# A change to a kernel

A Trainium2 kernel in raw Bass. Each change is traced through the code before it is run; then its result is given, and at the end why.

## The inputs

From the reference program:

~~~python
D_MODEL = 1024
BATCH = 1
SEQ = 256
DEPTH = 1
N_HEADS = 16
HEAD_DIM = 64
ATTN_WIDTH = N_HEADS * HEAD_DIM
MOBA_BLOCK = 256
MOBA_TOPK = 3
Q_CHUNK = 16
SSD_EXPAND = 2
D_INNER = SSD_EXPAND * D_MODEL
SSD_HEAD_DIM = 64
SSD_HEADS = D_INNER // SSD_HEAD_DIM
N_GROUPS = 4
HEADS_PER_GROUP = SSD_HEADS // N_GROUPS
D_STATE = 128
CONV_K = 4
SSD_CHUNK = 128
D_XBC = D_INNER + 2 * N_GROUPS * D_STATE
N_BRANCHES = 2
COL_Q = ATTN_WIDTH
COL_K = 2 * ATTN_WIDTH
COL_V = 3 * ATTN_WIDTH
COL_Z = COL_V + D_INNER
COL_XBC = COL_Z + D_XBC
COL_DT = COL_XBC + SSD_HEADS
N_IN = COL_DT + N_BRANCHES * D_MODEL
N_EXPERTS = 32
TOP_K = 4
D_FF = D_MODEL
SWIGLU_LIMIT = 7.0
SWIGLU_ALPHA = 1.702
MOE_BLOCK = 256
NORM_EPS = 1e-6
NEG_INF = -1e30
kernel_name = 'hybrid_moba_ssd_gated_moe'
_drawn_inputs = setup_inputs
def setup_inputs(seed: int = 0) -> dict:
    key = jax.random.key(seed)
    ks = jax.random.split(key, 24)
    def nrm(k, shape, scale):
        return jax.random.normal(k, shape, jnp.float32) * scale
    dt0 = jnp.exp(jax.random.uniform(ks[8], (DEPTH, SSD_HEADS), jnp.float32,
                                     minval=math.log(1e-3), maxval=math.log(1e-1)))
    return {
        'x': nrm(ks[0], (BATCH, SEQ, D_MODEL), 1.0),
        'ln1_w': 1.0 + nrm(ks[1], (DEPTH, D_MODEL), 0.01),
        'w_in': nrm(ks[2], (DEPTH, D_MODEL, N_IN), D_MODEL ** -0.5),
        'gate_b': nrm(ks[3], (DEPTH, N_BRANCHES, D_MODEL), 0.01),
        'q_norm_w': 1.0 + nrm(ks[4], (DEPTH, HEAD_DIM), 0.01),
        'k_norm_w': 1.0 + nrm(ks[5], (DEPTH, HEAD_DIM), 0.01),
        'conv_w': nrm(ks[6], (DEPTH, CONV_K, D_XBC), CONV_K ** -0.5),
        'conv_b': nrm(ks[7], (DEPTH, D_XBC), 0.01),
        'dt_bias': dt0 + jnp.log(-jnp.expm1(-dt0)),
        'a_log': jnp.log(jax.random.uniform(ks[9], (DEPTH, SSD_HEADS), jnp.float32, minval=1.0, maxval=16.0)),
        'd_skip': 1.0 + nrm(ks[10], (DEPTH, SSD_HEADS), 0.01),
        'ssd_norm_w': 1.0 + nrm(ks[11], (DEPTH, D_INNER), 0.01),
        'w_o_attn': nrm(ks[12], (DEPTH, ATTN_WIDTH, D_MODEL), ATTN_WIDTH ** -0.5),
        'w_o_ssd': nrm(ks[13], (DEPTH, D_INNER, D_MODEL), D_INNER ** -0.5),
        'w_out': nrm(ks[14], (DEPTH, D_MODEL, D_MODEL), D_MODEL ** -0.5),
        'ln2_w': 1.0 + nrm(ks[15], (DEPTH, D_MODEL), 0.01),
        'w_router': nrm(ks[16], (DEPTH, D_MODEL, N_EXPERTS), D_MODEL ** -0.5),
        'b_router': nrm(ks[17], (DEPTH, N_EXPERTS), 0.01),
        'w_gate_up': nrm(ks[18], (DEPTH, N_EXPERTS, D_MODEL, 2 * D_FF), D_MODEL ** -0.5),
        'b_gate_up': nrm(ks[19], (DEPTH, N_EXPERTS, 2 * D_FF), 0.01),
        'w_down': nrm(ks[20], (DEPTH, N_EXPERTS, D_FF, D_MODEL), D_FF ** -0.5),
        'b_down': nrm(ks[21], (DEPTH, N_EXPERTS, D_MODEL), 0.01),
    }
def setup_inputs(seed=0):
    import zlib
    import numpy as np
    out = dict(_drawn_inputs(seed))
    spreads = {}
    factors = {'gate_b': 7.106,
     'q_norm_w': 6.051,
     'k_norm_w': 3.749,
     'd_skip': 2.798,
     'ssd_norm_w': 2.691,
     'b_gate_up': 8.0,
     'b_down': 8.0}
    for name, (base, spread) in spreads.items():
        noise = np.random.default_rng([zlib.crc32(name.encode()), seed]).standard_normal(out[name].shape)
        drawn = base * np.exp(spread * noise) if base else spread * noise
        out[name] = jnp.asarray(drawn.astype(out[name].dtype))
    for name, factor in factors.items():
        out[name] = (out[name] * factor).astype(out[name].dtype)
    return out
~~~

## The kernel

This version passes the check below. Parts that the changes do not touch are left out, as marked.

~~~python
from contextlib import ExitStack
import concourse.bass as bass
from concourse import mybir
F32 = mybir.dt.float32
F32R = mybir.dt.float32r
I32 = mybir.dt.int32
U32 = mybir.dt.uint32
ALU = mybir.AluOpType
ACT = mybir.ActivationFunctionType
AX = mybir.AxisListType
P = 128
T = 256
NT = T // P
D = 1024
KD = D // P
HEADS, HD = 16, 64
INNER = 2048
SH, SP_ = 32, 64
G, HG = 4, 8
NC_ = 2
EXPERTS, TOPK = 32, 4
FF = 1024
EPS = 1e-6
COL_V, COL_Z, COL_XBC, COL_DT, COL_G = 2048, 3072, 5120, 8192, 8224
ROWS = 64
OVER = T * TOPK // ROWS
TABLE = EXPERTS + OVER + 1
# ... lines 28 to 33 stand in the diff
PRODUCTS = (
    [("q", 0), ("q", 1), ("k", 0), ("k", 1), ("v", 0), ("v", 1)]
    + [("ga", 0), ("ga", 1), ("gs", 0), ("gs", 1)]
    + [("xbc", j) for j in range(6)]
    + [("woa", 0), ("woa", 1)]
    + [("z", g) for g in range(G)]
    + [("wos", 0), ("wos", 1), ("wout", 0), ("wout", 1)]
)
INDEX = {pr: n for n, pr in enumerate(PRODUCTS)}
SLABS_OF = [4 if kind == "wos" else 2 for kind, _ in PRODUCTS]
# ... lines 44 to 49 stand in the diff
    TURNS[name] = len(TURN_SPLIT)
    TURN_SPLIT.extend([split] * count)
_turns("h", 4, True)
for _j in range(2):
    _turns(("q", _j), 2, False)
for _j in range(2):
    _turns(("k", _j), 2, False)
# ... lines 57 to 65 left out
XS, BT, CT, BTOK, CBM, EE, XDT, XDEC, XSD = 0, 4096, 5120, 6144, 6656, 7680, 9728, 10240, 10752
# ... lines 67 to 69 left out
HALF, SUM, GM, UC, SIG, T1, ACTV = 3072, 3584, 4096, 4352, 4608, 4864, 5120
ROUTE, BRAW, BDOWN = 5376, 7168, 9216
OVT = 5376
WORK = 11264
def decoder_layer(nc, x, ln1_w, w_in, gate_b, q_norm_w, k_norm_w, conv_w, conv_b, dt_bias, a_log,
                  d_skip, ssd_norm_w, w_o_attn, w_o_ssd, w_out, ln2_w, w_router, b_router,
                  w_gate_up, b_gate_up, w_down, b_down, out):
    x_d = x[0].rearrange("(t p) d -> p t d", p=P)
    out_d = out[0].rearrange("(t p) d -> p t d", p=P)
    def slab_source(n, s):
        kind, j = PRODUCTS[n]
        w, col = {
            "q": (w_in, N * j), "k": (w_in, 1024 + N * j), "v": (w_in, COL_V + N * j),
            "ga": (w_in, COL_G + N * j), "gs": (w_in, COL_G + D + N * j),
            "xbc": (w_in, COL_XBC + N * j), "z": (w_in, COL_Z + N * j),
            "woa": (w_o_attn, N * j), "wos": (w_o_ssd, N * j), "wout": (w_out, N * j),
# ... lines 86 to 93 stand in the diff
            return ctx.enter_context(nc.sbuf_tensor(name, shape, dt))
        def sem(name):
            return ctx.enter_context(nc.semaphore(name))
        raw = sb("raw", [P, RAW, 4, N])
        w_hi = sb("w_hi", [P, RING, 4, N], F32R)
        w_lo = sb("w_lo", [P, RING, 4, N], F32R)
        part_a = sb("part_a", [P, 2, 2048], F32R)
        part_b = sb("part_b", [P, 8192], F32R)
        work = sb("work", [P, WORK])
# ... lines 103 to 120 left out
        pu = ctx.enter_context(nc.psum_tensor("pu", [P, 4, N], F32))
        pt = ctx.enter_context(nc.psum_tensor("pt", [P, 2, N], F32))
        pa = ctx.enter_context(nc.psum_tensor("pa", [P, N], F32))
        pb = ctx.enter_context(nc.psum_tensor("pb", [P, N], F32))
        raw_in = [sem(f"raw_in{i}") for i in range(RAW)]
# ... lines 126 to 134 left out
        hi_ready = sem("hi_ready")
        lo_ready = sem("lo_ready")
        slab_used = sem("slab_used")
# ... lines 138 to 211 left out
        bsel_ready = sem("bsel_ready")
        gather_out = sem("gather_out")
        gather_read = sem("gather_read")
        ptab_out = sem("ptab_out")
        ptab_ready = sem("ptab_ready")
        grow_ready = sem("grow_ready")
        unit_out = sem("unit_out")
        unit_read = sem("unit_read")
        half_ready = sem("half_ready")
        gm_ready = sem("gm_ready")
        sig_ready = sem("sig_ready")
# ... lines 223 to 227 left out
        d_hi = sem("d_hi")
# ... lines 229 to 233 left out
        def w(at, n, *shape):
            v = work[:, at:at + n]
# ... lines 236 to 250 left out
        pt_all = pt[:, :, :].rearrange("p a n -> p (a n)")
        xeT = part_b[:, 0:1024].rearrange("p (k r) -> p k r", k=KD)
        actT = part_b[:, 1024:2048].rearrange("p (k r) -> p k r", k=KD)
        d_parts = [part_b[:, 2048 + 1024 * i:3072 + 1024 * i] for i in range(2)]
        b_gu = part_b[0:64, 4096:6144]
        p_rt = part_b[:, 6144:6400]
        p_tr = part_b[:, 6400:6656].rearrange("p (t r) -> p t r", t=NT)
        b_sel = part_b[0:64, 6656:6784]
# ... lines 259 to 271 left out
        def _(sp):
            sp.dma_start(resid[:, :, :], x_d).then_inc(x_in, 16)
            g = 0
            for n in range(len(PRODUCTS)):
                for s in range(SLABS_OF[n]):
                    if g >= RAW:
                        sp.wait_ge(lo_ready, g - RAW + 1)
                    sp.dma_start(raw[:, g % RAW, :, :], slab_source(n, s)).then_inc(raw_in[g % RAW], 16)
# ... lines 280 to 286 stand in the diff
            sp.wait_ge(tables, 2)
            n_over = sp.value_load(over_i[0:1, 0:1], min_val=0, max_val=OVER)
            with sp.If(n_over > 0):
                sp.wait_ge(over_tables, 1)
                with sp.Fori(EXPERTS, n_over + EXPERTS) as i:
                    e = sp.value_load(over_i[0:1, bass.ds(i - (EXPERTS - 1), 1)], min_val=0, max_val=EXPERTS - 1)
                    expert(i, e)
            sp.wait_ge(final, 2)
            sp.dma_start(out_d, mixed[:, :, :]).then_inc(out_done, 16)
            sp.wait_ge(out_done, 16)
        @block.gpsimd
        def _(pool):
# ... lines 299 to 301 left out
            for j, src in enumerate((dt_bias, a_log, d_skip)):
                pool.dma_start(head_row[:, j, :], src.partition_broadcast(P).rearrange("p a d -> p (a d)")).then_inc(params_in, 16)
            for j, src in enumerate((q_norm_w, k_norm_w)):
# ... lines 305 to 307 left out
            def link(ins):
                step[0] += 1
                ins.then_inc(pool_step, 1)
                pool.wait_ge(pool_step, step[0])
# ... lines 312 to 325 left out
            link(pool.iota(iota_i[:, :], pattern=[[0, 2], [1, ROWS]], base=0, channel_multiplier=0))
# ... lines 327 to 344 left out
            for n in range(NC_ * G):
# ... lines 346 to 357 left out
                else:
                    pool.nop().then_inc(xdt_ready, 1)
# ... lines 360 to 369 left out
            for i in range(2):
                pool.dma_start(work[32 * i:32 * i + 32, BRAW:BRAW + 2048], b_gate_up[0]).then_inc(bias_in, 16)
            pool.dma_start(work[0:32, BDOWN:BDOWN + 1024], b_down[0]).then_inc(bias_in, 16)
            pool.dma_start(w(LN2, D), ln2_w.partition_broadcast(P).rearrange("p a d -> p (a d)")).then_inc(ln_in, 16)
        @block.tensor
        def _(pe):
            def split_products(dst, stat_parts, move_parts, first, last):
                passes = [(0, 0), (0, 1), (1, 0)]
                for q, (a, b) in enumerate(passes):
                    last_mm = pe.matmul(dst, stat_parts[a], move_parts[b], start=first and q == 0, stop=last and q == 2)
                return last_mm
            def product(n):
# ... lines 382 to 390 left out
                for s in range(SLABS_OF[n]):
                    g = FIRST_SLAB[n] + s
                    pe.wait_ge(lo_ready, g + 1)
                    for t in range(4 if kind == "xbc" else NT):
                        for kk in range(4):
                            k = 4 * s + kk
                            if kind == "xbc":
                                dst = pu[:, base + t // 2, T * (t % 2):T * (t % 2 + 1)]
                                cols = slice(P * t, P * (t + 1))
                                for q, (a, b) in enumerate([(0, 0), (0, 1), (1, 0)]):
                                    mm = pe.matmul(dst, (w_hi, w_lo)[a][:, g % RING, kk, cols], hT[b][:, k, :],
                                                   start=k == 0 and q == 0 and t % 2 == 0, stop=k == k_tiles - 1 and q == 2,
                                                   skip_group_check=t % 2 == 1)
                            else:
                                mm = split_products(pu[:, base + t, :], [m[:, k, P * t:P * (t + 1)] for m in moving],
                                                    [w_hi[:, g % RING, kk, :], w_lo[:, g % RING, kk, :]],
                                                    k == 0, k == k_tiles - 1)
                    mm.then_inc(slab_used, 1)
                pe.wait_ge(slab_used, FIRST_SLAB[n] + SLABS_OF[n])
                pe.nop().then_inc(prod_out, 1)
            def turn(n, blocks):
# ... lines 412 to 415 left out
                for q, b in enumerate(blocks):
                    mm = pe.transpose(pt[:, n % 2, P * q:P * (q + 1)], b, ident[:, :])
                mm.then_inc(turn_out, 1)
            def turns_of_tokens(first, src, count):
                for r in range(count):
                    turn(first + r, [src(t, 2 * r + m) for m in range(2) for t in range(NT)])
# ... lines 422 to 429 left out
            for t in range(NT):
                for k in range(KD):
                    for q in range(4):
                        mm = pe.matmul(pb[:, SH * t:SH * (t + 1)], hT[q // 2][:, k, P * t:P * (t + 1)],
                                       (small_hi, small_lo)[q % 2][:, k, :], start=k == 0 and q == 0, stop=k == KD - 1 and q == 3)
            mm.then_inc(dt_out, 1)
# ... lines 436 to 445 left out
            pe.matmul(pb[:, 320:352], ones[:, :], dtb[:, 8, 0:SH], start=True, stop=True).then_inc(cs_out, 1)
# ... lines 447 to 453 left out
            def scores(hd):
# ... lines 455 to 460 left out
                rows = slice(HD * r, HD * (r + 1))
                pe.matmul(pt[:, hd % 2, 0:P], qT[rows, m, 0:P], kT[rows, m, 0:P], start=True, stop=True)
                pe.matmul(pt[:, hd % 2, P:3 * P], qT[rows, m, P:T], kT[rows, m, :], start=True, stop=True).then_inc(scores_out, 1)
            def turn_probs(hd):
# ... lines 465 to 468 left out
                for q in range(3):
                    mm = pe.transpose(pa[:, P * q:P * (q + 1)], pr[:, P * (0, 1, 2)[q]:P * (q + 1)], ident[:, :])
                mm.then_inc(probs_turned, 1)
            def values(hd):
# ... lines 473 to 479 left out
                rows = slice(HD * r, HD * (r + 1))
                cols = slice(HD * hd, HD * (hd + 1))
                pe.matmul(pb[rows, 0:P], v_sb[:, 0, cols], p_t[:, 0:P], start=True, stop=True)
                pe.matmul(pb[rows, P:T], v_sb[:, 0, cols], p_t[:, P:2 * P], start=True, stop=False)
                pe.matmul(pb[rows, P:T], v_sb[:, 1, cols], p_t[:, 2 * P:3 * P], start=False, stop=True).then_inc(pv_out, 1)
# ... lines 485 to 493 left out
            def xbc_turns(j):
                first = TURNS[("xbc", j)]
                if j == 0:
                    pe.wait_ge(scores_read, HEADS)
                for r in range(2):
                    for m in range(2):
                        pe.wait_ge(silu_done, 4 * j + 2 * r + m + 1)
                    n = first + r
                    if n >= 2:
                        pe.wait_ge(turn_hi, n - 1)
                    for m in range(2):
                        for t in range(NT):
                            mm = pe.transpose(pt[:, n % 2, T * t + P * m:T * t + P * (m + 1)],
                                              w(SILU + T * m, T)[:, P * t:P * (t + 1)], ident[:, :])
                    mm.then_inc(turn_out, 1)
# ... lines 509 to 516 left out
            for n in range(NC_ * G):
                c, g = divmod(n, G)
                mm = pe.matmul(pt_all[:, P * n:P * (n + 1)], bT[:, g, P * c:P * (c + 1)], cT[:, g, P * c:P * (c + 1)],
                               start=True, stop=True)
            mm.then_inc(cb_out, 1)
            def sums(n):
# ... lines 523 to 527 left out
                for hh in range(HG):
                    a = dtb[:, 8, SH * c + HG * g + hh:SH * c + HG * g + hh + 1].broadcast_to([P, P])
                    mm = pe.matmul(pt_all[:, P * hh:P * (hh + 1)], a, upper[:, :], start=True, stop=True)
                mm.then_inc(csb_out, 1)
            sums(0)
            for n in range(NC_ * G):
# ... lines 534 to 541 left out
                for hh in range(HG):
                    mm = pe.matmul(pa[:, SP_ * hh:SP_ * (hh + 1)], m_b[:, hh, :], w(XDT, N)[:, SP_ * hh:SP_ * (hh + 1)],
                                   start=True, stop=True)
                if c == 0:
                    mm.then_inc(y_out, 1)
                    if g >= 1:
                        pe.wait_ge(state_ready, g)
                    pe.matmul(pb[:, :], b_tok[:, g, :], w(XDEC, N), start=True, stop=True).then_inc(state_out, 1)
                else:
                    pe.wait_ge(state_ready, G)
                    pe.matmul(pb[:, :], cT[:, g, P:T], state[:, g, :], start=True, stop=True).then_inc(y_out, 1)
# ... lines 553 to 578 left out
            for t in range(NT):
                for k in range(KD):
                    for q in range(4):
                        mm = pe.matmul(pb[:, EXPERTS * t:EXPERTS * (t + 1)], oT[q // 2][:, k, P * t:P * (t + 1)],
                                       (small_hi, small_lo)[q % 2][:, k, :], start=k == 0 and q == 0, stop=k == KD - 1 and q == 3)
            mm.then_inc(logits_out, 1)
# ... lines 585 to 587 left out
            pe.matmul(pb[:, 64:96], strict, m_sel[:, 0, :], start=True, stop=True)
            pe.matmul(pb[:, 96:128], strict, m_sel[:, 1, :], start=True, stop=False)
            pe.matmul(pb[:, 96:128], ones[:, :], m_sel[:, 0, :], start=False, stop=True)
            for t in range(NT):
                pe.matmul(pb[:, 128:160], ones[:, :], m_sel[:, t, :], start=t == 0, stop=t == NT - 1)
            for t in range(NT):
                mm = pe.transpose(pa[0:EXPERTS, P * t:P * (t + 1)], gate[:, t, 0:EXPERTS], ident[:, :])
            mm.then_inc(rank_out, 1)
            pe.wait_ge(weights_tc, 1)
            pe.wait_ge(bias_in, 48)
            for t in range(NT):
                for hf in range(2):
                    mm = pe.matmul(pu[:, 2 * t + hf, :], w(ROUTE + 640, T)[0:EXPERTS, P * t:P * (t + 1)],
                                   w(BDOWN, D)[0:EXPERTS, N * hf:N * (hf + 1)], start=True, stop=True)
            mm.then_inc(acc_open, 1)
            def gather(half, before):
                before()
                for kk in range(4):
                    k = 4 * half + kk
                    for part in range(2):
                        for t in range(NT):
                            mm = pe.matmul(pb[:, P * kk + ROWS * part:P * kk + ROWS * (part + 1)],
                                           h2s[part][:, t, P * k:P * (k + 1)], p_tr[:, t, 0:ROWS],
                                           start=t == 0, stop=t == NT - 1)
# ... lines 612 to 618 stand in the diff
                            mm = pe.matmul(pu[:, 2 * t + hf, :], p_rt[:, P * t:P * (t + 1)],
                                           d_parts[part][:, N * hf:N * (hf + 1)], start=False, stop=True,
# ... lines 621 to 651 stand in the diff
                    pe.nop().then_inc(turn_start, 1)
                    act = work[0:ROWS, ACTV:ACTV + 256]
                    for m in range(2):
                        mm = pe.transpose(pa[:, ROWS * (2 * j + m):ROWS * (2 * j + m + 1)], act[:, P * m:P * (m + 1)],
                                          ident[0:ROWS, 0:ROWS])
                    mm.then_inc(at_out, 1)
                gate_up(0)
                combine(i)
                for t in range(NT):
                    pe.transpose(pb[:, P * t:P * (t + 1)], p_tr[:, t, :].bitcast(F32), ident[:, :])
                for t in range(NT):
                    mm = pe.matmul(pb[0:ROWS, T:T + 1], p_tr[:, t, 0:ROWS].bitcast(F32), gate[:, t, bass.ds(i, 1)],
                                   start=t == 0, stop=t == NT - 1)
                mm.then_inc(ptab_out, 1)
                for v in range(1, 4):
                    gate_up(v)
                    turn_act(v - 1)
                def before_a():
                    pe.wait_ge(p_ready, i + (2 + shift))
                    pe.wait_ge(ptab_ready, i + 1)
                    pe.wait_ge(grow_ready, i + 1)
# ... lines 673 to 690 stand in the diff
                tile(i, 0)
            n_over = pe.value_load(over_i[0:1, 0:1], min_val=0, max_val=OVER)
            with pe.If(n_over > 0):
                gather(0, lambda: (pe.wait_ge(p_ready, EXPERTS + 2), pe.wait_ge(gather_read, 2 * EXPERTS + 2)))
                gather(1, lambda: pe.wait_ge(gather_read, 2 * EXPERTS + 3))
                with pe.Fori(EXPERTS, n_over + EXPERTS) as i:
                    tile(i, 1)
            combine(n_over + EXPERTS)
        @block.scalar
        def _(act):
            step = [0]
            def link(ins):
                step[0] += 1
                ins.then_inc(act_step, 1)
                act.wait_ge(act_step, step[0])
            def hi(g):
                act.wait_ge(raw_in[g % RAW], 16 * (g // RAW + 1))
                if g >= RING:
                    act.wait_ge(slab_used, g - RING + 1)
                act.activation(w_hi[:, g % RING, :, :], raw[:, g % RAW, :, :], ACT.Copy).then_inc(hi_ready, 1)
# ... lines 711 to 713 left out
            def turned(n, dst, shape=None):
                act.wait_ge(turn_out, n + 1)
                src = pt[:, n % 2, :]
                act.activation(dst, src.rearrange("p (a b) -> p a b", a=shape) if shape else src, ACT.Copy).then_inc(turn_hi, 1)
            def norm(at, src, out_stat, done_before):
# ... lines 719 to 722 left out
                act.activation(stat[:, out_stat + 2:out_stat + 4], stat[:, out_stat:out_stat + 2], ACT.Sqrt,
                               bias=eps[:, 0:1], scale=1.0 / D).then_inc(root, 1)
# ... lines 725 to 731 left out
            act.activation(small_hi[:, :, :], w_small[:, :, :], ACT.Copy).then_inc(small_split_hi, 1)
            def qk(n):
# ... lines 734 to 741 left out
                act.activation(stat[:, 32:48], stat[:, 0:16], ACT.Sqrt, bias=eps[:, 0:1], scale=1.0 / HD).then_inc(root, 1)
# ... lines 743 to 754 left out
            act.activation(conv_col[:, :], pa[:, 0:120], ACT.Copy).then_inc(conv_cols, 1)
# ... lines 756 to 762 left out
            for j in range(2):
# ... lines 764 to 767 left out
                act.activation(v_sb[:, :, N * j:N * (j + 1)], pu[:, base:base + 2, :], ACT.Copy).then_inc(read_act, 1)
                act.wait_ge(read_act, j + 1)
                act.nop().then_inc(v_ready, 1)
                if j == 0:
                    qk_turned(3)
            def exps(hd):
# ... lines 774 to 776 left out
                act.activation(pr[:, 0:P], pr[:, 0:P], ACT.Exp, bias=stat[:, st:st + 1], scale=SCALE,
                               accum_out=stat[:, st + 2:st + 3]).then_inc(exp_done, 1)
                act.activation(pr[:, P:3 * P], pr[:, P:3 * P], ACT.Exp, bias=stat[:, st + 1:st + 2], scale=SCALE,
                               accum_out=stat[:, st + 3:st + 4]).then_inc(exp_done, 1)
            def probs_back(hd):
# ... lines 782 to 784 left out
                act.activation(w(PT + 3 * P * (hd % 2), 3 * P), pa[:, 0:3 * P], ACT.Copy).then_inc(pt_ready, 1)
            def o_part(hd):
                if hd % 2 == 1:
                    m = hd // 2
                    act.wait_ge(pv_out, hd + 1)
                    act.activation(oT[0][:, m, :], pb[:, 0:T], ACT.Copy).then_inc(o_hi, 1)
            def gates(n):
# ... lines 792 to 795 left out
                act.activation(v, v, ACT.Sigmoid).then_inc(gate_ready, 1)
# ... lines 797 to 808 left out
            def silus(j):
                for m in range(4):
                    u = 4 * j + m
                    act.wait_ge(conv_done, u + 1)
                    src = w(CONV + T * (u % 2), T)
                    if j < 4:
                        if u >= 2:
                            act.wait_ge(turn_out, TURNS[("xbc", 0)] + u // 2)
                        dst = w(SILU + T * (u % 2), T)
# ... lines 818 to 834 left out
            for n in range(NC_ * G):
                decay(n)
                if 1 <= n <= G:
                    act.wait_ge(state_out, n)
                    act.activation(state[:, n - 1, :], pb[:, :], ACT.Copy).then_inc(state_ready, 1)
                if n == 1 or n == 4:
                    split(INDEX[("woa", n // 4)] + 1)
            for g in range(G):
                n = INDEX[("z", g)]
                split(n + 1, range(RING) if g == G - 1 else None)
# ... lines 845 to 848 left out
                act.nop().then_inc(silu_z, 1)
# ... lines 850 to 854 left out
                act.activation(stat[:, 8 + 2 * g:10 + 2 * g], stat[:, 2 * g:2 * g + 2], ACT.Sqrt,
                               bias=eps[:, 0:1], scale=1.0 / N).then_inc(gated_root, 1)
                for r in range(2):
                    turned(TURNS[("z", g)] + r, yT[0][:, 4 * g + 2 * r:4 * g + 2 * r + 2, :], 2)
            split(INDEX[("wos", 0)], [RING])
# ... lines 860 to 867 left out
            act.activation(small_hi[:, :, :], w_small[:, :, :], ACT.Copy).then_inc(small_split_hi, 1)
            act.wait_ge(bias_in, 48)
            act.activation(b_gu, work[0:64, BRAW:BRAW + 2048], ACT.Copy).then_inc(bias_hi, 1)
            act.wait_ge(x2_ready, 2)
            norm(N2SQ, resid, 16, 6)
            for t in range(NT):
                act.wait_ge(h2_ready, t + 1)
                act.activation(h2s[0][:, t, :], w(H2, 2048, NT)[:, t, :], ACT.Copy).then_inc(h2_hi, 1)
# ... lines 876 to 879 left out
            act.activation(ex, ex, ACT.Exp).then_inc(route_exp, 1)
            act.wait_ge(rank_out, 1)
            act.activation(w(ROUTE + 640, T)[0:EXPERTS, :], pa[0:EXPERTS, 0:T], ACT.Copy).then_inc(weights_tc, 1)
            def gathered(half, count):
                act.wait_ge(gather_out, count)
                act.activation(xeT[:, 4 * half:4 * half + 4, :], pb[:, :].rearrange("p (k r) -> p k r", k=4),
# ... lines 886 to 924 stand in the diff
                tile(i, 0)
            n_over = act.value_load(over_i[0:1, 0:1], min_val=0, max_val=OVER)
            with act.If(n_over > 0):
                gathered(0, 2 * EXPERTS + 3)
                gathered(1, 2 * EXPERTS + 4)
# ... lines 930 to 935 stand in the diff
            def link(ins):
                step[0] += 1
                ins.then_inc(dve_step, 1)
                dve.wait_ge(dve_step, step[0])
            def lo(g):
                dve.wait_ge(hi_ready, g + 1)
                dve.tensor_tensor(w_lo[:, g % RING, :, :], raw[:, g % RAW, :, :], w_hi[:, g % RING, :, :],
                                  ALU.subtract).then_inc(lo_ready, 1)
# ... lines 944 to 946 left out
            def turned_lo(n, dst, hi_part):
                dve.wait_ge(turn_hi, n + 1)
                dve.tensor_tensor(dst, pt[:, n % 2, :].rearrange("p (a b) -> p a b", a=2), hi_part, ALU.subtract).then_inc(turn_lo, 1)
# ... lines 950 to 961 left out
            dve.tensor_tensor(small_lo[:, :, :], w_small[:, :, :], small_hi[:, :, :], ALU.subtract).then_inc(small_split, 1)
            dve.wait_ge(params_in, 16 * 7)
            link(dve.tensor_tensor(qk_row[:, 1, :], qk_row[:, 0, :], qk_row[:, 1, :], ALU.mult))
            def qk(n):
# ... lines 966 to 977 left out
                if kind == "q":
                    dve.tensor_tensor(qn, src, r, ALU.mult).then_inc(read_dve, 1)
                    dve.wait_ge(read_dve, n + 1)
                    dve.nop().then_inc(qk_ready, 1)
# ... lines 982 to 989 left out
            link(dve.tensor_tensor(dtb[:, 0, :].rearrange("p (t h) -> p t h", t=NT), pb[:, 0:64].rearrange("p (t h) -> p t h", t=NT), b2, ALU.add))
# ... lines 991 to 1008 left out
            link(dve.tensor_copy(dtb[:, 5, :], pb[:, 256:320]))
            dve.tensor_tensor(dtb[:, 6, 0:SH], pb[:, 320:352], dtb[:, 5, 0:SH], ALU.subtract).then_inc(decay_ready, 1)
# ... lines 1011 to 1016 left out
            def masked(hd):
# ... lines 1018 to 1022 left out
                dve.tensor_tensor(pr, pt[:, hd % 2, 0:3 * P], mask[:, :], ALU.add).then_inc(scores_read, 1)
# ... lines 1024 to 1034 left out
            def o_part(hd):
                if hd % 2 == 1:
                    m = hd // 2
                    dve.wait_ge(o_hi, m + 1)
                    dve.tensor_tensor(oT[1][:, m, :], pb[:, 0:T], oT[0][:, m, :], ALU.subtract).then_inc(o_lo, 1)
            def gates(n):
# ... lines 1041 to 1049 left out
                dve.nop().then_inc(row_used, 1)
                dve.nop().then_inc(gate_sum, 1)
# ... lines 1052 to 1063 left out
            def convolve(j):
# ... lines 1065 to 1069 left out
                for m in range(4):
                    u = 4 * j + m
                    src = pu[:, 2 * (n % 2) + m // 2, T * (m % 2):T * (m % 2 + 1)]
# ... lines 1073 to 1085 left out
                dve.nop().then_inc(read_dve, 1)
# ... lines 1087 to 1092 left out
            def decay(n):
# ... lines 1094 to 1100 left out
                dve.tensor_tensor(e, pt_all.rearrange("p (h l) -> p h l", l=P), cs, ALU.subtract).then_inc(csb_read, 1)
                dve.wait_ge(csb_read, n + 1)
                dve.tensor_scalar(e, e, 0.0, None, ALU.min).then_inc(decay_arg, 1)
            def y_sum(n):
# ... lines 1105 to 1108 left out
                if c == 1:
                    ec = dtb[:, 10, HG * g:HG * (g + 1)].rearrange("p (h a) -> p h a", a=1).broadcast_to([P, HG, SP_])
                    tmp = w(XDEC, N, HG)
                    link(dve.tensor_tensor(tmp, pb[:, :].rearrange("p (h q) -> p h q", h=HG), ec, ALU.mult))
# ... lines 1113 to 1136 left out
            for g in range(G):
                n = INDEX[("z", g)]
                split(n + 1, range(RING) if g == G - 1 else None)
# ... lines 1140 to 1152 left out
                dve.nop().then_inc(row_used, 1)
                for q in range(2):
                    kk = slice(4 * g + 2 * q, 4 * g + 2 * q + 2)
                    turned_lo(TURNS[("z", g)] + q, yT[1][:, kk, :], yT[0][:, kk, :])
# ... lines 1157 to 1165 left out
            split(INDEX[("wos", 0)], [RING])
# ... lines 1167 to 1174 left out
            dve.tensor_tensor(small_lo[:, :, :], w_small[:, :, :], small_hi[:, :, :], ALU.subtract).then_inc(small_split, 1)
            dve.wait_ge(bias_hi, 1)
            dve.tensor_tensor(b_gu[32:64, :], work[32:64, BRAW:BRAW + 2048], b_gu[32:64, :], ALU.subtract).then_inc(bias_split, 1)
# ... lines 1178 to 1186 left out
            for t in range(NT):
                dve.wait_ge(h2_hi, t + 1)
                dve.tensor_tensor(h2s[1][:, t, :], w(H2, 2048, NT)[:, t, :], h2s[0][:, t, :], ALU.subtract).then_inc(h2_split, 1)
# ... lines 1190 to 1200 left out
            link(dve.tensor_tensor(logit, pb[:, 0:64].rearrange("p (t e) -> p t e", t=NT),
# ... lines 1202 to 1207 left out
            dve.tensor_tensor(ex, top[:, :, 0:TOPK], top[:, :, 0:1].broadcast_to([P, NT, TOPK]), ALU.subtract).then_inc(route_exp_arg, 1)
# ... lines 1209 to 1225 left out
            dve.tensor_tensor(w(ROUTE + 512, P), upper[:, :], ident[:, :], ALU.subtract).then_inc(chosen, 1)
            dve.wait_ge(rank_out, 1)
            rk = w(ROUTE + 64, 64, NT)
            link(dve.tensor_scalar(rk, pb[:, 64:128].rearrange("p (t e) -> p t e", t=NT), 1.0, None, ALU.add))
            link(dve.tensor_tensor(rk, rk, m_sel, ALU.mult))
            link(dve.tensor_scalar(slot[:, :, 0:EXPERTS], rk, -1.0, None, ALU.add))
            link(dve.tensor_copy(count[:, :], pb[:, 128:160]))
            dve.nop().then_inc(tables, 1)
            link(dve.tensor_scalar(rk[:, 0, :], count[:, :], ROWS + 0.5, None, ALU.is_gt))
            for q in (2, 3):
                link(dve.scalar_tensor_tensor(rk[:, 0, :], count[:, :], ROWS * q + 0.5, rk[:, 0, :], ALU.is_gt, ALU.add))
# ... lines 1237 to 1247 stand in the diff
                for t in range(NT):
                    ins = dve.tensor_scalar(p_tr[:, t, :], iota_r[:, :], slot[:, t, bass.ds(i, 1)], None, ALU.is_equal)
                ins.then_inc(p_ready, 1)
            def bias_select(i):
# ... lines 1252 to 1260 stand in the diff
                    s_ = work[0:ROWS, SUM:SUM + N]
                    dve.tensor_tensor(s_, pt[0:ROWS, v % 2, :], work[0:ROWS, HALF:HALF + N], ALU.add).then_inc(unit_read, 1)
                    dve.wait_ge(unit_read, i * 6 + (v + 7))
                    gu = s_.rearrange("p (f two) -> p f two", two=2)
                    dve.tensor_scalar(work[0:ROWS, GM:GM + 256], gu[:, :, 0], LIMIT, None, ALU.min).then_inc(gm_ready, 1)
                    dve.tensor_scalar(work[0:ROWS, UC:UC + 256], gu[:, :, 1], LIMIT, -LIMIT, ALU.min, ALU.max)
                def swiglu(v):
                    dve.wait_ge(sig_ready, i * 4 + (v + 1))
                    if v == 0:
                        dve.wait_ge(ptab_ready, i + 1)
                        dve.tensor_copy(g_row[:, :], pb[0:ROWS, T:T + 1]).then_inc(grow_ready, 1)
                        dve.wait_ge(grow_ready, i + 1)
                    if v >= 1:
                        dve.wait_ge(at_out, i * 4 + v)
                    dve.scalar_tensor_tensor(work[0:ROWS, T1:T1 + 256], work[0:ROWS, GM:GM + 256], g_row[:, 0:1],
                                             work[0:ROWS, SIG:SIG + 256], ALU.mult, ALU.mult).then_inc(over_step, 1)
                    dve.wait_ge(over_step, i * 4 + (v + 1))
                    dve.scalar_tensor_tensor(work[0:ROWS, ACTV:ACTV + 256], work[0:ROWS, UC:UC + 256], 1.0,
                                             work[0:ROWS, T1:T1 + 256], ALU.add, ALU.mult).then_inc(act_ready, 1)
                def at_lo_part(j):
# ... lines 1281 to 1306 stand in the diff
                tile(i, 0)
            n_over = dve.value_load(over_i[0:1, 0:1], min_val=0, max_val=OVER)
            with dve.If(n_over > 0):
                flags = w(OVT, 96)
                number = w(OVT + 96, 96)
                passes = w(OVT + 192, 96)
                which = w(OVT + 288, 96)
                slots = w(OVT + 384, 96)
                values_ = w(OVT + 480, 16)
                pick = work[:, OVT + 512:OVT + 512 + 16 * 96].rearrange("p (j m) -> p j m", j=OVER)
                prod = work[:, OVT + 2048:OVT + 2048 + 16 * 96].rearrange("p (j m) -> p j m", j=OVER)
                def along(a):
                    return a.rearrange("p (b m) -> p b m", b=1).broadcast_to([P, OVER, 96])
                for q in (1, 2, 3):
                    cut = slice(32 * (q - 1), 32 * q)
                    link(dve.tensor_scalar(flags[:, cut], count[:, :], ROWS * q + 0.5, None, ALU.is_gt))
                    link(dve.memset(passes[:, cut], float(ROWS * q)))
# ... lines 1324 to 1332 left out
                for t in range(NT):
                    for q in (1, 2, 3):
                        link(dve.tensor_scalar(slots[:, 32 * (q - 1):32 * q], slot[:, t, 0:EXPERTS], float(-ROWS * q), None, ALU.add))
# ... lines 1336 to 1339 left out
                    link(dve.tensor_tensor(prod, pick, along(slots), ALU.mult))
                    link(dve.tensor_reduce(gate[:, t, EXPERTS:EXPERTS + OVER], prod, AX.X, ALU.add))
                dve.nop().then_inc(over_tables, 1)
                dve.wait_ge(gather_out, 2 * EXPERTS + 2)
                one_hot(EXPERTS)
                bias_select(EXPERTS)
# ... lines 1346 to 1351 stand in the diff
                                  ALU.add).then_inc(final, 1)
_INS = ["x", "ln1_w", "w_in", "gate_b", "q_norm_w", "k_norm_w", "conv_w", "conv_b", "dt_bias", "a_log",
        "d_skip", "ssd_norm_w", "w_o_attn", "w_o_ssd", "w_out", "ln2_w", "w_router", "b_router",
        "w_gate_up", "b_gate_up", "w_down", "b_down"]
def kernel(**inputs):
    import numpy as _np
# ... lines 1358 to 1365 left out
    args.append(nc.dram_tensor("out_0", (1, T, D), F32, kind="ExternalOutput").ap())
# ... lines 1367 to 1369 left out
~~~

## The check

Each version is built for the chip and then run in the instruction-level simulator with its race detector on. The run must end, and the outputs must be finite and agree with the reference within bounds. A version can fail by a data race, a semaphore race, a deadlock, NaN or inf, wrong values, a read of memory that it has not written, or a refusal by the build. The simulator fills memory that was never written with NaN and refuses most reads of bytes that still belong to an earlier tile.

## Change 1, to the kernel above

~~~diff
--- before.py
+++ after.py
@@ -28,6 +28,8 @@
 N = 512
 RAW, RING = 4, 3
 SLABS = 12
+NATIVE = RAW - 1
+SPLIT_SLABS = SLABS * (RAW - 1) // RAW
 SCALE = HD ** -0.5
 MASKED = -1e30
 LIMIT, ALPHA = 7.0, 1.702
@@ -44,6 +46,8 @@
 FIRST_SLAB = [sum(SLABS_OF[:n]) for n in range(len(PRODUCTS))]
 MIXER_SLABS = sum(SLABS_OF)
 READ_BY_ACT = [kind in ("v", "z") for kind, _ in PRODUCTS]
+def splits_before(s):
+    return s // RAW * (RAW - 1) + s % RAW
 TURNS = {}
 TURN_SPLIT = []
 def _turns(name, count, split):
@@ -86,8 +90,8 @@
         }[kind]
         return w[0, 4 * P * s:4 * P * (s + 1), col:col + N].rearrange("(k p) n -> p k n", p=P)
     def expert_slab_source(e, s):
-        w, u = (w_gate_up, s // 2) if s < 8 else (w_down, s // 2 - 4)
-        rows = w[0, bass.ds(e, 1), 4 * P * (s % 2):4 * P * (s % 2 + 1), N * u:N * (u + 1)]
+        w, u, half = (w_gate_up, s // 2, s % 2) if s < 8 else (w_down, s % 2, s // 2 - 4)
+        rows = w[0, bass.ds(e, 1), 4 * P * half:4 * P * (half + 1), N * u:N * (u + 1)]
         return rows.rearrange("a (k p) n -> p (a k) n", p=P)
     with ExitStack() as ctx:
         def sb(name, shape, dt=F32):
@@ -280,7 +284,10 @@
                     g += 1
             def expert(i, e):
                 for s in range(SLABS):
-                    sp.wait_ge(lo_ready, i * SLABS + (MIXER_SLABS + s - RAW + 1))
+                    if s % RAW == NATIVE:
+                        sp.wait_ge(slab_used, i * SLABS + (MIXER_SLABS + s - RAW + 1))
+                    else:
+                        sp.wait_ge(lo_ready, i * SPLIT_SLABS + (MIXER_SLABS + splits_before(s - RAW) + 1))
                     sp.dma_start(raw[:, s % RAW, :, :], expert_slab_source(e, s)).then_inc(raw_in[s % RAW], 16)
             with sp.Fori(0, EXPERTS) as i:
                 expert(i, i)
@@ -612,7 +619,6 @@
                 mm.then_inc(gather_out, 1)
             def combine(i):
                 pe.wait_ge(unit_read, i * 6 + 6)
-                pe.wait_ge(d_hi, i * 2 + 2)
                 for t in range(NT):
                     for hf in range(2):
                         for part in range(2):
@@ -621,31 +627,31 @@
                                            skip_group_check=True)
                 mm.then_inc(combined, 1)
             def tile(i, shift):
-                def unit_slab(v, s, operand, first, last):
-                    g = 2 * v + s
-                    slot_ = (MIXER_SLABS + g) % RING
-                    pe.wait_ge(lo_ready, i * SLABS + (MIXER_SLABS + g + 1))
-                    for kk in range(4):
-                        for part, ring in enumerate((w_hi, w_lo)):
-                            mm = pe.matmul(pt[:, v % 2, :], operand[:, 4 * s + kk, :], ring[:, slot_, kk, :],
-                                           start=first and s == 0 and kk == 0 and part == 0,
-                                           stop=last and s == 1 and kk == 3 and part == 1)
+                def slab(s, bank, operand, first, last):
+                    half = s % 2 if s < 8 else s // 2 - 4
+                    if s % RAW == NATIVE:
+                        pe.wait_ge(raw_in[NATIVE], i * (16 * SLABS // RAW) + 16 * ((MIXER_SLABS + s) // RAW + 1))
+                        for kk in range(4):
+                            mm = pe.matmul(pt[:, bank, :], operand[:, 4 * half + kk, :].bitcast(F32), raw[:, NATIVE, kk, :],
+                                           start=first and kk == 0, stop=last and kk == 3)
+                    else:
+                        pe.wait_ge(lo_ready, i * SPLIT_SLABS + (MIXER_SLABS + splits_before(s) + 1))
+                        for kk in range(4):
+                            for part, ring in enumerate((w_hi, w_lo)):
+                                mm = pe.matmul(pt[:, bank, :], operand[:, 4 * half + kk, :], ring[:, s % RAW, kk, :],
+                                               start=first and kk == 0 and part == 0, stop=last and kk == 3 and part == 1)
                     mm.then_inc(slab_used, 1)
-                def done(v):
-                    pe.wait_ge(slab_used, i * SLABS + (MIXER_SLABS + 2 * v + 2))
-                    pe.nop().then_inc(unit_out, 1)
+                    if last:
+                        pe.wait_ge(slab_used, i * SLABS + (MIXER_SLABS + s + 1))
+                        pe.nop().then_inc(unit_out, 1)
                 def gate_up(v):
-                    if v < 2:
-                        pe.wait_ge(unit_read, i * 6 + 6)
-                    else:
-                        pe.wait_ge(unit_read, i * 6 + (v + 5))
                     if v == 0:
                         pe.wait_ge(bsel_ready, i + (1 + shift))
                         pe.wait_ge(gather_read, i * 2 + (2 + 2 * shift))
+                    pe.wait_ge(unit_read, i * 6 + (v + 5))
                     pe.matmul(pt[:, v % 2, :], b_sel, b_gu[:, N * v:N * (v + 1)], start=True, stop=False)
                     for s in range(2):
-                        unit_slab(v, s, xeT, False, True)
-                    done(v)
+                        slab(2 * v + s, v % 2, xeT, False, s == 1)
                 def turn_act(j):
                     pe.wait_ge(act_ready, i * 4 + (j + 1))
                     pe.wait_ge(at_lo, i * 4 + (j + 4))
@@ -673,18 +679,19 @@
                 gather(0, before_a)
                 pe.wait_ge(unit_read, i * 6 + 9)
                 pe.wait_ge(at_lo, i * 4 + 6)
-                unit_slab(4, 0, actT, True, True)
+                slab(8, 0, actT, True, False)
+                pe.wait_ge(unit_read, i * 6 + 10)
+                slab(9, 1, actT, True, False)
                 gather(1, lambda: pe.wait_ge(gather_read, i * 2 + (3 + 2 * shift)))
                 turn_act(3)
                 pe.wait_ge(at_lo, i * 4 + 8)
-                unit_slab(4, 1, actT, True, True)
-                done(4)
-                pe.wait_ge(unit_read, i * 6 + 10)
-                for s in range(2):
-                    unit_slab(5, s, actT, True, True)
-                done(5)
+                slab(10, 0, actT, False, True)
+                slab(11, 1, actT, False, True)
             pe.wait_ge(bias_split, 1)
             pe.wait_ge(tables, 3)
+            for bank in range(2):
+                mm = pe.matmul(pt[:, bank, :], b_sel, b_gu[:, 0:N], start=True, stop=True)
+            mm.then_inc(unit_out, 6)
             gather(0, lambda: pe.wait_ge(p_ready, 1))
             gather(1, lambda: pe.wait_ge(gather_read, 1))
             with pe.Fori(0, EXPERTS) as i:
@@ -886,39 +893,53 @@
                                ACT.Copy).then_inc(gather_read, 1)
             def tile(i, shift):
                 def hi_part(s):
-                    g = MIXER_SLABS + s
-                    act.wait_ge(raw_in[g % RAW], i * (16 * SLABS // RAW) + 16 * (g // RAW + 1))
-                    act.wait_ge(slab_used, i * SLABS + (g - RING + 1))
-                    act.activation(w_hi[:, g % RING, :, :], raw[:, g % RAW, :, :], ACT.Copy).then_inc(hi_ready, 1)
+                    act.wait_ge(raw_in[s % RAW], i * (16 * SLABS // RAW) + 16 * ((MIXER_SLABS + s) // RAW + 1))
+                    act.wait_ge(slab_used, i * SLABS + (MIXER_SLABS + s - RAW + 1))
+                    act.activation(w_hi[:, s % RAW, :, :], raw[:, s % RAW, :, :], ACT.Copy).then_inc(hi_ready, 1)
+                def half(v):
+                    act.wait_ge(unit_out, i * 6 + (v + 7))
+                    act.activation(work[0:ROWS, HALF:HALF + N], pt[ROWS:P, v % 2, :], ACT.Copy).then_inc(half_ready, 1)
+                def sigmoid(v):
+                    act.wait_ge(gm_ready, i * 4 + (v + 1))
+                    act.activation(work[0:ROWS, SIG:SIG + 256], work[0:ROWS, GM:GM + 256], ACT.Sigmoid,
+                                   scale=ALPHA).then_inc(sig_ready, 1)
+                def one_hot_turned():
+                    act.wait_ge(ptab_out, i + 1)
+                    act.activation(p_rt, pb[:, 0:T], ACT.Copy).then_inc(ptab_ready, 1)
                 def at_hi_part(j):
                     act.wait_ge(at_out, i * 4 + (j + 1))
                     act.activation(actT[:, 2 * j:2 * j + 2, 0:ROWS],
                                    pa[:, P * j:P * (j + 1)].rearrange("p (k r) -> p k r", k=2), ACT.Copy).then_inc(at_hi, 1)
-                for v in range(6):
-                    hi_part(2 * v)
-                    if v == 1:
-                        pass
-                    hi_part(2 * v + 1)
-                    if v < 4:
-                        act.wait_ge(unit_out, i * 6 + (v + 1))
-                        act.activation(work[0:ROWS, HALF:HALF + N], pt[ROWS:P, v % 2, :], ACT.Copy).then_inc(half_ready, 1)
-                        act.wait_ge(gm_ready, i * 4 + (v + 1))
-                        act.activation(work[0:ROWS, SIG:SIG + 256], work[0:ROWS, GM:GM + 256], ACT.Sigmoid,
-                                       scale=ALPHA).then_inc(sig_ready, 1)
-                        if v == 0:
-                            act.wait_ge(ptab_out, i + 1)
-                            act.activation(p_rt, pb[:, 0:T], ACT.Copy).then_inc(ptab_ready, 1)
-                        if v >= 1:
-                            at_hi_part(v - 1)
-                    if v == 3:
-                        gathered(0, i * 2 + (3 + 2 * shift))
-                    if v == 4:
-                        gathered(1, i * 2 + (4 + 2 * shift))
-                        at_hi_part(3)
-                    if v >= 4:
-                        act.wait_ge(unit_out, i * 6 + (v + 1))
-                        act.activation(d_parts[0][:, N * (v - 4):N * (v - 3)], pt[:, v % 2, :], ACT.Copy).then_inc(d_hi, 1)
-            act.nop().then_inc(d_hi, 2)
+                hi_part(0)
+                down_hi(i, 0)
+                hi_part(1)
+                down_hi(i, 1)
+                hi_part(2)
+                half(0)
+                one_hot_turned()
+                sigmoid(0)
+                hi_part(4)
+                at_hi_part(0)
+                hi_part(5)
+                half(1)
+                sigmoid(1)
+                hi_part(6)
+                at_hi_part(1)
+                half(2)
+                sigmoid(2)
+                hi_part(8)
+                at_hi_part(2)
+                gathered(0, i * 2 + (3 + 2 * shift))
+                hi_part(9)
+                half(3)
+                sigmoid(3)
+                hi_part(10)
+                gathered(1, i * 2 + (4 + 2 * shift))
+                at_hi_part(3)
+            def down_hi(i, u):
+                act.wait_ge(unit_out, i * 6 + (u + 5))
+                act.activation(d_parts[0][:, N * u:N * (u + 1)], pt[:, u, :], ACT.Copy).then_inc(d_hi, 1)
+            act.wait_ge(slab_used, MIXER_SLABS)
             gathered(0, 1)
             gathered(1, 2)
             with act.Fori(0, EXPERTS) as i:
@@ -930,6 +951,8 @@
                 with act.Fori(EXPERTS, n_over + EXPERTS) as i:
                     tile(i, 1)
                 act.nop()
+            for u in range(2):
+                down_hi(n_over + EXPERTS, u)
         @block.vector
         def _(dve):
             step = [0]
@@ -1237,11 +1260,9 @@
             link(dve.tensor_reduce(over[:, 0:1], rk[:, 0, :], AX.X, ALU.add))
             link(dve.tensor_copy(over_i[0:1, 0:1], over[0:1, 0:1]))
             dve.nop().then_inc(tables, 1)
-            for q in range(2):
-                link(dve.memset(d_parts[q].bitcast(F32), 0.0))
             link(dve.memset(p_rt.bitcast(F32), 0.0))
             link(dve.memset(b_sel.bitcast(F32), 0.0))
-            dve.nop().then_inc(unit_read, 6)
+            dve.nop().then_inc(unit_read, 4)
             dve.nop().then_inc(at_lo, 4)
             dve.nop().then_inc(tables, 1)
             def one_hot(i):
@@ -1252,9 +1273,8 @@
                 dve.tensor_scalar(b_sel[:, 0:ROWS], ones[0:64, 0:ROWS], esel[:, bass.ds(i, 1)], None, ALU.mult).then_inc(bsel_ready, 1)
             def tile(i, shift):
                 def lo_part(s):
-                    g = MIXER_SLABS + s
-                    dve.wait_ge(hi_ready, i * SLABS + (g + 1))
-                    dve.tensor_tensor(w_lo[:, g % RING, :, :], raw[:, g % RAW, :, :], w_hi[:, g % RING, :, :],
+                    dve.wait_ge(hi_ready, i * SPLIT_SLABS + (MIXER_SLABS + splits_before(s) + 1))
+                    dve.tensor_tensor(w_lo[:, s % RAW, :, :], raw[:, s % RAW, :, :], w_hi[:, s % RAW, :, :],
                                       ALU.subtract).then_inc(lo_ready, 1)
                 def clamp(v):
                     dve.wait_ge(half_ready, i * 4 + (v + 1))
@@ -1281,26 +1301,36 @@
                     dve.wait_ge(at_hi, i * 4 + (j + 1))
                     dve.tensor_tensor(actT[:, 2 * j:2 * j + 2, ROWS:P], pa[:, P * j:P * (j + 1)].rearrange("p (k r) -> p k r", k=2),
                                       actT[:, 2 * j:2 * j + 2, 0:ROWS], ALU.subtract).then_inc(at_lo, 1)
-                for v in range(6):
-                    lo_part(2 * v)
-                    lo_part(2 * v + 1)
-                    if v < 4:
-                        clamp(v)
-                        swiglu(v)
-                        if v >= 1:
-                            at_lo_part(v - 1)
-                    if v == 1:
-                        dve.wait_ge(ptab_out, i + 1)
-                        one_hot(i + 1)
-                    if v == 3:
-                        dve.wait_ge(unit_out, i * 6 + 4)
-                        bias_select(i + 1)
-                    if v == 4:
-                        at_lo_part(3)
-                    if v >= 4:
-                        dve.wait_ge(d_hi, i * 2 + (v - 1))
-                        dve.tensor_tensor(d_parts[1][:, N * (v - 4):N * (v - 3)], pt[:, v % 2, :],
-                                          d_parts[0][:, N * (v - 4):N * (v - 3)], ALU.subtract).then_inc(unit_read, 1)
+                lo_part(0)
+                down_lo(i, 0)
+                lo_part(1)
+                down_lo(i, 1)
+                lo_part(2)
+                clamp(0)
+                swiglu(0)
+                lo_part(4)
+                dve.wait_ge(ptab_out, i + 1)
+                one_hot(i + 1)
+                at_lo_part(0)
+                lo_part(5)
+                clamp(1)
+                swiglu(1)
+                lo_part(6)
+                at_lo_part(1)
+                clamp(2)
+                swiglu(2)
+                lo_part(8)
+                at_lo_part(2)
+                lo_part(9)
+                clamp(3)
+                swiglu(3)
+                bias_select(i + 1)
+                lo_part(10)
+                at_lo_part(3)
+            def down_lo(i, u):
+                dve.wait_ge(d_hi, i * 2 + (u + 1))
+                dve.tensor_tensor(d_parts[1][:, N * u:N * (u + 1)], pt[:, u, :], d_parts[0][:, N * u:N * (u + 1)],
+                                  ALU.subtract).then_inc(unit_read, 1)
             one_hot(0)
             bias_select(0)
             with dve.Fori(0, EXPERTS) as i:
@@ -1346,6 +1376,8 @@
                 with dve.Fori(EXPERTS, n_over + EXPERTS) as i:
                     tile(i, 1)
                 dve.nop()
+            for u in range(2):
+                down_lo(n_over + EXPERTS, u)
             dve.wait_ge(combined, n_over + (EXPERTS + 1))
             for t in range(NT):
                 dve.tensor_tensor(mixed[:, t, :], resid[:, t, :], pu[:, 2 * t:2 * t + 2, :].rearrange("p a n -> p (a n)"),
~~~

### Trace

1. The diff, hunk by hunk.
 - Constants: `NATIVE` = 3, `SPLIT_SLABS` = 9, and `splits_before`.
 - `expert_slab_source`: slabs 8 to 11 become (u, half) = (0,0), (1,0), (0,1), (1,1).
 - SP `expert`: waits on `slab_used` for slot 3 and on `lo_ready` otherwise.
 - PE `combine`: loses its `d_hi` wait.
 - PE `tile`: gets `slab`, with native fp32 products from `raw` slot 3. The down products are spread over `pt` banks 0 and 1.
 - PE prologue: two matmuls of `b_sel` and `b_gu` into `pt`, with `unit_out` += 6.
 - ACT and DVE: new orders, with `down_hi` and `down_lo` moved into the next tile. There is a new ACT wait on `slab_used`.
 - DVE prologue: `unit_read` starts at 4 and the `d_parts` memsets are gone. The `unit_out` wait before `bias_select(i + 1)` is gone.
 - Epilogue: `down_hi` and `down_lo` once more.

2. Base counts. `PRODUCTS` has 26 entries, 24 with 2 slabs and 2 with 4, so `MIXER_SLABS` = 56. 56 % 4 = 0, so `s % RAW` continues the raw slots. 56 % 3 = 2, so ring numbering changes from the mixer's `g % RING` to `s % RAW`.

3. Does the new ring numbering overwrite a mixer slab in use? Mixer slab 54 sits in ring slot 0. `hi_part(0)` at i = 0 asks only for `slab_used` >= 53. The added `act.wait_ge(slab_used, MIXER_SLABS)` asks for 56 first, which frees all three slots. At i = 1, s = 0 the wait is 65, and slab 8 of tile 0 is number 56 + 9 = 65. At s = 4 it is 12i + 57, slab 0 of that tile. `w_lo` follows through `hi_ready`.

4. Raw refills. For s = 0, i = 0 SP waits for `lo_ready` >= 56 - 3 + 1 = 54; slab 52 gave 53, so this is one stricter and safe. For i = 1 it waits for 63, and slab 8 is the seventh split slab: 56 + 7 = 63. For s = 3 it waits for `slab_used` 12i + 56, so slab 55 or the previous slab 11 has been consumed. For s = 7 the value is 12i + 60 (slab 3), and for s = 11 it is 12i + 64 (slab 7). Each raw slot gets three DMAs a tile, which is 48, matching `16 * SLABS // RAW`. Each refill follows a reader that waited for the full count, so no two DMAs share a semaphore in flight.

5. Is the native product legal and right? `raw[:, NATIVE, kk, :]` is F32 in SBUF and `operand.bitcast(F32)` gives F32 on the other side. Columns 0:64 hold the high part and 64:128 the low part, so both rows of products keep full weights. PE `half` = `s // 2 - 4` agrees with the DMA source for s = 8 to 11. Slab 8 starts bank 0, slab 9 starts bank 1, and slabs 10 and 11 go on with first=False. The groups are in different banks, so neither start clears the other's bits.

6. `unit_out` and `unit_read`. `unit_out` is 6 after the prologue, `gate_up(v)` makes 6i + v + 7, and slabs 10 and 11 make 6i + 11 and 6i + 12. `down_hi(i, u)` waits for 6i + u + 5: 5 and 6 at i = 0, 11 and 12 at i = 1, as needed. `unit_read` starts at 4; `down_lo` gives 6i + 5 and 6i + 6, and `clamp(v)` gives 6i + v + 7, equal to its own wait. `gate_up(v)` waits for 6i + v + 5, which is the last reader of bank v % 2. Slab 8 waits for `clamp(2)` and slab 9 for `clamp(3)`. The bank accesses are ordered.

7. The removed `d_hi` wait in `combine`: it asks for `unit_read` 6i + 6, and `down_lo` increments only after `d_hi`. Both halves of `d_parts` are therefore written, at i = 0 too, from the prologue's `pt`. `p_rt` is zero there, so finite values add nothing. The next `down_hi` follows slab 10 on PE, after `combine`.

8. Can the new orders deadlock? One tile: hi0/lo0, down 0, hi1/lo1 and down 1 release `gate_up(0)` and `combine`, then `ptab_out`. `one_hot_turned` and `sigmoid(0)` follow; DVE `swiglu(0)` gives `act_ready`. `gate_up(1)` needs lo2 and raw slab 3, both available. `turn_act(0)` releases `at_hi_part(0)`, then hi5 and lo5 release `gate_up(2)`. `turn_act(1)` needs `act_ready` 4i + 2 from `swiglu(1)`. hi8 needs slab 4 used, and `gathered(0)` needs `gather(0)`, which needs `p_ready` i + 2, made before lo5. Slab 9 needs `clamp(3)`, which follows hi9 and `half(3)`, both independent of slab 9. hi10 needs slab 6 and `gathered(1)` needs `gather(1)`, issued after slab 9. No cycle. The last `combine` finds 6(32 + n_over) + 6 after the epilogue.

9. `b_sel` inside the loop: does `bias_select(i + 1)` overwrite it while `gate_up(3)` reads? The old `unit_out` wait went, but `clamp(3)` waits for `half_ready`, and `half(3)` waits for `unit_out` 6i + 10. That orders it behind the last bias product.

10. `b_sel` in the prologue has a new reader. PE: `pe.wait_ge(bias_split, 1)`, `pe.wait_ge(tables, 3)`, then for both banks `pe.matmul(pt[:, bank, :], b_sel, b_gu[:, 0:N], ...)`. The memset of `b_sel` is linked before the third `tables` increment, so that write is ordered. DVE then runs `one_hot(0)` and `bias_select(0)`. The latter is the single `tensor_scalar(b_sel[:, 0:ROWS], ...)` with `bsel_ready`. Does any wait hold it behind the matmuls? `one_hot` has only two `tensor_scalar` writes of `p_tr` and a `p_ready` increment; `bias_select` has none. The DVE's first wait afterwards is `hi_ready` in `lo_part(0)`, past the write.

11. The other direction: does PE wait for `bias_select(0)` before the matmuls? `bsel_ready` is first awaited in `gate_up(0)`, later. So PE reads `b_sel[0:64, 0:128]`, released by the third `tables` increment, and DVE writes `b_sel[0:64, 0:64]` right behind giving that same increment. The Trainium skill's overview says engines run in parallel and synchronize only through semaphores, and that unsynchronized access to the same memory is a hazard. Before the change the first read was in `gate_up(0)`, behind `bsel_ready`. The overlap is of 64 partitions by 64 columns.

12. Would it show in values? Either content times finite `b_gu` is finite, and the zero `p_rt` hides it in `combine(0)`. The harm is the unordered access itself.

13. Weighing: counts, banks, ring slots and order close. The prologue read of `b_sel` against `bias_select(0)` is unordered on every schedule and comes before the first tile. The forecast is a data race on `b_sel`, with no wrong value expected to precede it.

Verdict before the run: it fails with a data race (chance of passing: 8 in 100).

### Result

The version failed with a data race.

~~~text
RaceCondition: Single-core race (core 0)
WRITE(part_b) without proper synchronization with prior op READ(part_b) which is PE instruction #2196, but this WRITE is only synchronized with PE instructions through #2190.
Prior Instruction I-3056 :  PE Matmult out=[dt.float32@pt_set+512:[[1024, 128], [1, 512]]] in=[dt.float32r@part_b_set+4096:[[8192, 64], [1, 512]], dt.float32r@part_b_set+6656:[[8192, 64], [1, 128]]] start_tensor_calc=True stop_tensor_calc=True tile_size=(64, 128) tile_position=(0, 0)  update:S[unit_out]+=6
Current Instruction I-5512 : DVE TensorScalarPtr out=[dt.float32r@part_b_set+6656:[[8192, 64], [1, 64]]] in=[dt.float32@ones_set:[[128, 64], [1, 64]], dt.float32@esel_set:[[49, 64], [1, 1]]] op0=AluOpType.mult reverse0=False op1=AluOpType.bypass reverse1=False apply_transpose=False is_tensor_scalar_addr=False is_scalar_tensor_tensor=False is_tensor_tensor_scan=False negate_second_output=False  update:S[bsel_ready]++1
~~~

## Trying a fix

Steps 10 and 11 of the trace found this. PE I-3056 is the second prologue product, reading `b_sel` at part_b+6656, 64 x 128; DVE I-5512 is `bias_select(0)`, writing 64 x 64 there. The write needs a wait for that product's `unit_out` increment of 6.

~~~diff
--- before.py
+++ after.py
@@ -1333,4 +1333,5 @@
                                   ALU.subtract).then_inc(unit_read, 1)
             one_hot(0)
+            dve.wait_ge(unit_out, 6)
             bias_select(0)
             with dve.Fori(0, EXPERTS) as i:
~~~

`unit_out` reaches 6 only when the second prologue matmul completes, so both reads of `b_sel` precede the write. To get there PE needs, behind `bias_in` and ACT's `weights_tc`, which ACT gives after `rank_out` without a further wait on DVE, only `bias_split` and the third `tables` increment, both given earlier, so no cycle forms. The next `unit_out` increment, in `gate_up(0)`, follows `bsel_ready` and hence this wait. Later writes of `b_sel` stand behind `clamp(3)`. The remaining risk is a fault in the reordered tiles that the first stop hid. Chance of passing: 86 in 100.

The patched version passed the check.

The run confirms that one wait closes the race on `b_sel` and that no further fault stops the simulator; the patched version was not run on a chip. The patch cures the fault: `bias_select(0)` now follows both prologue reads. It gives up only the overlap of that write with those matmuls. The printed code shows no other place that needs the same wait.

## Why change 1 failed

The rule that decides is in the Trainium skill's overview: engines run in parallel, and only a semaphore orders their accesses to one memory. Before the change, the first reader of `b_sel` was `gate_up(0)`, behind `pe.wait_ge(bsel_ready, i + (1 + shift))`, so the write came first. The += 6 sits on the last prologue matmul, and the skill's page on TensorE has matmuls complete in program order. On a chip (not run), the code suggests no wrong output.

The trace in hindsight. Steps 10 and 11 decided it, and they hold: initialisation was ordered before the reads, but the next write was not ordered after them. The counts of steps 3, 4 and 6 hold when recounted: `lo_ready` 54 and 63, `slab_used` 53 and 65, `unit_out` 5, 6, 11 and 12, and `unit_read` 6i + v + 5. The patched version, which differs by one wait, settles the doubts closed in steps 3 to 9 as far as the simulator goes: ring renumbering, refills, native products, the removed `d_hi` wait and the new orders.

To carry over. When a dummy or priming matmul is added to a prologue, check every operand it reads against the next writer of those bytes on another engine. A wait that guarantees the operand was initialised does not hold back the engine that goes on to overwrite it.
